# A change to a kernel

A Trainium2 kernel in raw Bass. Each change is traced through the code before it is run; then its result is given, and at the end why.

## The inputs

From the reference program:

~~~python
D_MODEL = 1024
BATCH = 1
SEQ = 256
DEPTH = 2
CHUNK = 64
Q_BLOCK = 128
HEAD_DIM = 64
N_HEADS_DIFF = 4
N_HEADS_SB = 4
N_HEADS_FOX = 4
DIFF_VDIM = 2 * HEAD_DIM
WIDTH_DIFF = N_HEADS_DIFF * DIFF_VDIM
WIDTH_SB = N_HEADS_SB * HEAD_DIM
WIDTH_FOX = N_HEADS_FOX * HEAD_DIM
N_BRANCH = 3
ROPE_THETA = 10000.0
N_EXPERTS = 8
TOP_K = 2
D_FF = 3584
ALPHA = (2 * DEPTH) ** 0.25
BETA = (8 * DEPTH) ** -0.25
N_DENSE = (DEPTH + 1) // 2
N_MOE = DEPTH // 2
SPLIT_SIZES = (
    N_HEADS_DIFF * 2 * HEAD_DIM,
    N_HEADS_DIFF * 2 * HEAD_DIM,
    WIDTH_DIFF,
    WIDTH_SB, WIDTH_SB, WIDTH_SB,
    WIDTH_FOX, WIDTH_FOX, WIDTH_FOX,
    N_HEADS_FOX,
    N_BRANCH * D_MODEL,
)
N_IN = sum(SPLIT_SIZES)
kernel_name = "hybrid_diff_stickbreak_fox_moe_deepnorm"
~~~

The reference program's inputs, by name, type and shape:

~~~text
x: float32 [1, 256, 1024]
ln_in_g: float32 [1024]
ln_in_b: float32 [1024]
w_in: float32 [2, 1024, 6148]
b_forget: float32 [2, 4]
lam_q1: float32 [2, 64]
lam_k1: float32 [2, 64]
lam_q2: float32 [2, 64]
lam_k2: float32 [2, 64]
diff_norm_g: float32 [2, 128]
w_up_diff: float32 [2, 512, 1024]
w_up_sb: float32 [2, 256, 1024]
w_up_fox: float32 [2, 256, 1024]
w_out: float32 [2, 1024, 1024]
ln_mix_g: float32 [2, 1024]
ln_mix_b: float32 [2, 1024]
ln_ffn_g: float32 [2, 1024]
ln_ffn_b: float32 [2, 1024]
w_gate_dense: float32 [1, 1024, 3584]
w_up_dense: float32 [1, 1024, 3584]
w_down_dense: float32 [1, 3584, 1024]
w_router: float32 [1, 1024, 8]
b_router: float32 [1, 8]
w_gate_moe: float32 [1, 8, 1024, 3584]
w_up_moe: float32 [1, 8, 1024, 3584]
w_down_moe: float32 [1, 8, 3584, 1024]
~~~

## The kernel

This version passes the check below. Parts that the changes do not touch are left out, as marked.

~~~python
import math
from collections import namedtuple
from contextlib import ExitStack
import numpy as np
import concourse.bass as bass
from concourse import mybir
F32 = mybir.dt.float32
F32R = mybir.dt.float32r
I32 = mybir.dt.int32
ALU = mybir.AluOpType
ACT = mybir.ActivationFunctionType
AX = mybir.AxisListType.X
P = 128
D = 1024
SEQ = 256
DEPTH = 2
TILES = SEQ // P
KT = D // P
CHUNK = 64
HD = 64
N_EXP = 8
# ... lines 22 to 33 left out
SLOTS_A, SLOTS = 7, 16
# ... lines 35 to 39 left out
SEQUENCE = [("F", 0), ("S", 1), ("G", 0), ("S", 2), ("B", 3), ("S", 4), ("B", 5), ("S", 6), ("S", 7)]
STATIC_ITEMS = len(SEQUENCE) - 1
# ... lines 42 to 46 left out
OVER, TWICE = 5, 2 * N_EXP
# ... lines 48 to 63 left out
JOB = [(0, 0, 2), (0, 1, 3), (1, 0, 4), (1, 1, 5)]
# ... lines 65 to 68 left out
COLS = {}
# ... lines 70 to 74 left out
    COLS[_name] = (N_CONST, N_CONST + _n)
# ... lines 76 to 154 left out
def slot_of(g):
    if g < MOE_BASE:
        return g % SLOTS_A
    if g >= LOOP_BASE:
        g = LOOP_BASE - SLOTS + (g - LOOP_BASE) % LOOP_SLOTS
    k = (g - MOE_BASE) % SLOTS
    return (MOE_BASE + k) % 8 if k < 8 else k
SLOT_USES = {}
PREVIOUS_IN_SLOT = {}
for _g in range(LOOP_BASE + ITEM_UNITS):
    _before = [x for x in range(_g) if slot_of(x) == slot_of(_g)][-1:]
    PREVIOUS_IN_SLOT[_g] = _before[0] if _before else None
    SLOT_USES[_g] = 1 + (SLOT_USES[_before[0]] if _before else 0)
USES_PER_ITEM = ITEM_UNITS // LOOP_SLOTS
PAIR_USES = {}
for _g in range(MOE_BASE, LOOP_BASE + ITEM_UNITS, 2):
# ... lines 171 to 177 stand in the diff
HI_SLOT = {_g: _q % HRING if _g < MOE_BASE else (2, 3, 1)[(_q - FULL_MIX) % MOE_HRING]
           for _q, _g in enumerate(FULL_UNITS)}
HI_BEFORE = {_g: ([x for x in FULL_UNITS[:_q] if HI_SLOT[x] == HI_SLOT[_g]] or [None])[-1]
             for _q, _g in enumerate(FULL_UNITS)}
HI_LAST = [max(x for x in FULL_UNITS if x < MOE_BASE and HI_SLOT[x] == s) for s in range(HRING)]
for _g, _hk in F_PART.items():
    HI_BEFORE[_g] = ([x for x in F_PART if x < _g and F_PART[x] == _hk] or [None])[-1]
def build(nc, x, consts, ln_in, w_mix, b_forget, lam_qk, diff_g,
          ln_mix, ln_ffn, w_router, b_router, w_item, out):
    with ExitStack() as ctx:
        cursor = [18 * 1024]
# ... lines 189 to 201 stand in the diff
        lo_a = at("lo_a", [P, SLOTS_A + 1, 2048], F32R, ring_a_at)
        w_hi_at = cursor[0]
        w_hi = place("w_hi", [P, HRING, 2048], F32R)
        h = place("h", [P, TILES, D])
        act_at = cursor[0]
        act_hi = place("act_hi", [P, KT, SEQ], F32R)
        act_lo = place("act_lo", [P, KT, SEQ], F32R)
        cat = place("cat", [P, TILES, D])
        small = place("small", [P, 64])
# ... lines 211 to 217 stand in the diff
        prob_even = place("prob_even", [P, 2048])
        prob_odd = place("prob_odd", [P, 1024])
        sb_tmp = place("sb_tmp", [P, 1024])
        wT = place("wT", [P, 2, 4, P])
        qkT_at = cursor[0]
# ... lines 223 to 228 left out
        ln_gb = at("ln_gb", [P, 2, D], F32, p_at)
        hd_hi = at("hd_hi", [P, KT, SEQ], F32R, qkT_at)
        hd_lo = at("hd_lo", [P, KT, SEQ], F32R, qkT_at + KT * SEQ * 4)
        cursor[0] = gates_at
# ... lines 233 to 240 left out
        x_rt = at("x_rt", [P, KT, SEQ], F32, act_at)
        cursor[0] = act_at
        x_hi = place("x_hi", [P, KT, P], F32R)
        x_lo = place("x_lo", [P, KT, P], F32R)
        hidT_at = cursor[0]
        hid_hi = place("hid_hi", [P, KT, P], F32R)
        hid_lo = place("hid_lo", [P, KT, P], F32R)
# ... lines 248 to 260 stand in the diff
        assert cursor[0] <= ring_b_at, (cursor[0], ring_b_at)
        assert ln_at + 8192 <= ring_b_at + 8192, (ln_at, ring_b_at)
        def place_in_b(slot):
            return 14 - slot + 2 * (slot % 2)
        def raw(slot):
            return raw_a[:, slot, :] if slot <= SLOTS_A else raw_b[:, place_in_b(slot), :]
# ... lines 267 to 269 left out
        def w_lo(slot):
            return lo_a[:, slot, :] if slot <= SLOTS_A else lo_b[:, place_in_b(slot), :]
        def w_upper(g):
            return f_hi[:, F_PART[g], :] if g in F_PART else w_hi[:, HI_SLOT[g], :]
# ... lines 274 to 276 left out
        ident = c("ident")
# ... lines 278 to 307 left out
        mv = kept(TILES * 2).rearrange("p (t m) -> p t m", t=TILES)
        bst = kept(TILES * 12).rearrange("p (t c m) -> p t c m", t=TILES, c=2)
        rv = kept(4)
        idle = kept(1)
        rr = kept(4)
        rn = kept(4)
# ... lines 314 to 332 left out
        at_pos = route(N_EXP * N_EXP).rearrange("p (a b) -> p a b", a=N_EXP)
        vals = route(6 * N_EXP).rearrange("p (r e) -> p r e", r=6)
        rkm = vals[:, 0:2, :]
# ... lines 336 to 338 left out
        item_rk = tab[:, 0:2, :]
# ... lines 340 to 351 left out
        ps = ctx.enter_context(nc.psum_tensor("ps", [P, 8, 512], F32))
        def sem(name):
            return ctx.enter_context(nc.semaphore(name))
        s_raw = [sem(f"raw_loaded_{s}") for s in range(SLOTS_A)]
        s_pair = [sem(f"pair_loaded_{s}") for s in range(SLOTS // 2)]
        s_last = sem("last_unit_loaded")
        s_hi = sem("hi_split")
        s_lo = sem("lo_split")
        s_used = sem("unit_used")
        s_cst = sem("const_loaded")
        s_par = sem("params_loaded")
        s_x = [sem(f"x_loaded_{t}") for t in range(TILES)]
        s_id = sem("ident_loaded")
# ... lines 365 to 368 left out
        s_h = sem("h_ready")
        s_tp = sem("transposed")
        s_tph = sem("transposed_hi")
        s_tpl = sem("transposed_lo")
        s_y = sem("first_tile_summed")
        s_rv = sem("variance_ready")
# ... lines 375 to 430 left out
        s_dV = sem("down_lo")
# ... lines 432 to 436 left out
        s_dch = sem("vector_chain")
# ... lines 438 to 449 left out
        def arrival(g):
            if g < MOE_BASE:
                return s_raw[slot_of(g)], 16 * SLOT_USES[g]
            return s_pair[slot_of(g) // 2], 16 * PAIR_USES[g]
        class Item:
            def __init__(self, i, turn=None):
                self.turn = turn
                self.big = BIG[i]
                self.n = i if turn is None else turn + i
                kind, position = SEQUENCE[i]
                self.col = position if turn is None else turn + position
                self.size = ITEM_SIZE[kind]
                self.of = LAYOUT[kind]
                self.bigs = bigs_before(i)
                self.smalls = i - self.bigs if turn is None else turn + (i - self.bigs)
                self.at = ITEM_AT[i]
            def unit(self, k):
                return self.at + k if self.turn is None else self.turn * ITEM_UNITS + (self.at + k)
            def split(self, k):
                return SPLIT_INDEX[self.at + k]
            def arrival(self, k):
                semaphore, n = arrival(self.at + k)
                if self.turn is None:
                    return semaphore, n
                if k == ITEM_UNITS - 1:
                    return s_last, self.turn * 16 + 16
                return semaphore, self.turn * (16 * USES_PER_ITEM) + n
            def hi_slot(self, k):
                return HI_SLOT[self.at + k]
            def hi_free(self, k):
                return HI_BEFORE[self.at + k] + 1
            def next_banks(self):
                return (0, 1) if self.big else (1, 3)
            def next_split(self):
                return Item(self.n + 1) if not self.big and self.x_big() else None
            def split_from(self):
                return 3 if self.turn is None and self.n and Item(self.n - 1).next_split() else 0
            def next_col(self):
                return SEQUENCE[self.n + 1][1] if self.turn is None else self.col + 1
            def x_big(self):
                return self.turn is None and BIG[self.n + 1]
# ... lines 491 to 512 left out
        def _(sp):
            def load(g, src):
                slot, before = slot_of(g), PREVIOUS_IN_SLOT[g]
                if before is not None:
                    sp.wait_ge(s_used, before + 1)
                sp.dma_start(raw(slot)[:, 0:src.shape[-1]], src).then_inc(s_raw[slot], 16)
            def load_pair(g, src):
                slot, before = slot_of(g), PREVIOUS_IN_SLOT[g + 1]
                if before is not None:
                    sp.wait_ge(s_used, before + 1)
                elif slot <= SLOTS_A:
                    sp.wait_ge(s_used, HI_LAST[0] + 1)
                else:
                    sp.wait_ge(s_used, MOE_BASE)
                    if slot == SLOTS - 2:
                        sp.wait_ge(s_lnd, 2 * DEPTH)
                sp.dma_start(raw_pair(slot), src).then_inc(s_pair[slot // 2], 16)
# ... lines 530 to 540 stand in the diff
                for k in range(0 if l else 4, MIX_UNITS):
                    load(MIX_BASE[l] + k, w_mix[l, k, :, 0:mix_words(k)])
                if l == 0:
                    for k in range(ITEM_UNITS):
# ... lines 545 to 560 left out
            with sp.Fori(0, n) as j:
                e = sp.value_load(itab[0:1, bass.ds(j + SEQUENCE[STATIC_ITEMS][1], 1)], min_val=0, max_val=N_EXP - 1)
                for k in range(0, ITEM_UNITS - 2, 2):
                    slot = slot_of(LOOP_BASE + k)
                    hold(sp, s_used, j * ITEM_UNITS + (LOOP_BASE + k + 1 - LOOP_SLOTS + 1))
                    sp.dma_start(raw_pair(slot), w_item[bass.ds(e + 1, 1), k // 2].rearrange("a p n -> p (a n)")).then_inc(s_pair[slot // 2], 16)
# ... lines 567 to 569 left out
                for half, landed in enumerate((s_pair[slot // 2], s_last)):
                    src = w_item[bass.ds(e + 1, 1), k // 2, :, 2048 * half:2048 * half + 2048]
                    sp.dma_start(raw(slot + half), src.rearrange("a p n -> p (a n)")).then_inc(landed, 16)
            for t in range(TILES):
                for half in range(2):
                    cols = slice(512 * half, 512 * half + 512)
                    sp.wait_ge(s_h, norm_done(2 * DEPTH, t, half))
                    sp.dma_start(out[0, t * P:t * P + P, cols], h[:, t, cols]).then_inc(s_out, 16)
# ... lines 578 to 583 stand in the diff
            pool.dma_start(diffg2, diff_g.rearrange("(o l) f -> o l f", o=1).to_broadcast([P, DEPTH, P])).then_inc(s_par, 16)
            pool.dma_start(b_rt, b_router.to_broadcast([P, N_EXP])).then_inc(s_par, 16)
            pool.dma_start(w_rt[:], w_router[0].rearrange("(k p) e -> p k e", p=P)).then_inc(s_par, 16)
            for l in range(DEPTH):
                pool.wait_ge(s_tpl, l * 16 + 8)
                pool.dma_start(ln_gb[:], ln_mix[l:l + 1].to_broadcast([P, 2, D])).then_inc(s_gb, 16)
                pool.wait_ge(s_gm, l * 6 + 2)
                for t in range(TILES):
                    nc.gpsimd.tensor_tensor(cat[:, t, 0:512], gates[:, t, 0, 0:512], gates[:, t, 1, 0:512], ALU.add).then_inc(s_pch, 1)
                if l == 0:
                    pool.wait_ge(s_lnd, 2)
                    pool.dma_start(ln_gb[:], ln_ffn[l:l + 1].to_broadcast([P, 2, D])).then_inc(s_gb, 16)
            pool.wait_ge(s_used, LOOP_BASE)
            pool.dma_start(ln_gb_last[:], ln_ffn[DEPTH - 1:DEPTH].to_broadcast([P, 2, D])).then_inc(s_gbl, 16)
        @block.scalar
        def _(act):
            link_count = [0]
            def link(ins):
                link_count[0] += 1
                ins.then_inc(s_ach, 1)
                act.wait_ge(s_ach, link_count[0])
            def split(g, n=2048):
                slot = slot_of(g)
                act.wait_ge(*arrival(g))
                if HI_BEFORE[g] is not None:
                    act.wait_ge(s_used, HI_BEFORE[g] + 1)
                nc.scalar.activation(w_upper(g)[:, 0:n], raw(slot)[:, 0:n], ACT.Copy).then_inc(s_hi, 1)
            seeds = [0]
            def root(n):
                seeds[0] += 1
                act.wait_ge(s_rv, seeds[0])
                nc.scalar.activation(rr[:, 0:n], rv[:, 0:n], ACT.Sqrt).then_inc(s_rr, 1)
            def ready_root():
                nc.scalar.activation(idle, idle, ACT.Sqrt)
            def transposed_hi(job, hi, steps=range(4), layout=JOB):
                for step in steps:
                    t, half, bank = layout[step]
                    act.wait_ge(s_tp, job * 4 + (step + 1))
                    nc.scalar.activation(hi[:, 4 * half:4 * half + 4, t * P:t * P + P],
                                         ps[:, bank, :].rearrange("p (k n) -> p k n", k=4),
                                         ACT.Copy).then_inc(s_tph, 1)
            def router_copy(t):
                act.wait_ge(s_tp, 28 + 2 * t + 1)
                nc.scalar.activation(x_rt[:, 0:4, t * P:t * P + P], ps[:, LATE_JOB[2 * t][2], :].rearrange("p (k n) -> p k n", k=4),
                                     ACT.Copy).then_inc(s_rta, 1)
            def mixer(l):
# ... lines 630 to 644 left out
                for cc in range(6):
                    split(nb + 2 * cc + 3, words(2 * cc + 3))
                    split(nb + 2 * cc + 4, words(2 * cc + 4))
                    if cc >= 2:
                        act.wait_ge(s_used, nb + (2 * cc + 2))
# ... lines 650 to 671 left out
                def gates_copy(g):
                    act.wait_ge(s_used, nb + (U_GATE + 2 * g + 2))
# ... lines 674 to 700 left out
                def turned_copy(g):
                    for r in range(GROUPS[g][1] + 1):
                        bank = turned_bank(g, r)
                        act.wait_ge(s_wt, l * ROUNDS + (ROUNDS_BEFORE[g] + r + 1))
                        nc.scalar.activation(wT[:, bank - 6, :, :], ps[:, bank, :].rearrange("p (h n) -> p h n", h=4),
                                             ACT.Copy).then_inc(s_wte, 1)
                def heads_copy(g):
# ... lines 708 to 710 left out
                    nc.scalar.activation(cat[:, t, CAT_OFF[kind]:CAT_OFF[kind] + width], ps[:, heads_bank(g), 0:width],
                                         ACT.Copy).then_inc(s_pve, 1)
# ... lines 713 to 716 left out
                for g in range(1, 5):
                    exps_first(g)
                    split(nb + U_GATE + 2 * g + 3, words(U_GATE + 2 * g + 3))
                    if g >= 2:
# ... lines 721 to 732 stand in the diff
                exps(5)
                heads_copy(3)
                transposed_hi(l * 4 + 1, hd_hi, (0, 1), HEADS_JOB)
                turned_copy(4)
                turned_copy(5)
                root(4)
# ... lines 739 to 768 left out
            def dense():
# ... lines 770 to 772 left out
                def sigmoid(f):
                    act.wait_ge(s_used, DENSE_BASE + (6 * f if f else 2))
# ... lines 775 to 777 left out
                def hidden_hi(f):
                    act.wait_ge(s_dtr, f + 1)
                    nc.scalar.activation(dhid_hi[:, f % 2].rearrange("p t b n -> p t (b n)"), ps[:, 2:4, :], ACT.Copy).then_inc(s_dth, 1)
# ... lines 781 to 801 left out
            def copy_down_hi(it):
                act.wait_ge(s_used, it.unit(it.size))
                for half in range(2):
                    nc.scalar.activation(d_hi[:, 512 * half:512 * half + 512], ps[:, 4 + half, :], ACT.Copy).then_inc(s_dA, 1)
            def copy_tokens(n, big, banks):
                for b in range(2):
                    act.wait_ge(s_ga, n * 2 + (b + 1))
                    bank = banks[b]
                    if big:
                        nc.scalar.activation(x_hi[:, 4 * b:4 * b + 4, :], ps[:, bank, :].rearrange("p (k n) -> p k n", k=4),
                                             ACT.Copy).then_inc(s_xh, 1)
                    else:
                        nc.scalar.activation(x_small[:, 4 * b:4 * b + 4, :], ps[:, bank, 0:256].rearrange("p (k n) -> p k n", k=4),
                                             ACT.Copy).then_inc(s_xh, 1)
            def item(it, before=None, split_from=0):
                def splits(first, last, of=it):
                    for k in range(first, last + 1):
# ... lines 819 to 821 left out
                        act.wait_ge(*of.arrival(k))
                        act.wait_ge(s_used, of.hi_free(k))
                        nc.scalar.activation(w_hi[:, of.hi_slot(k), :], raw(slot), ACT.Copy).then_inc(s_hi, 1)
                def sigmoid(g):
                    act.wait_ge(s_used, it.unit(it.of.gate[g] + it.of.units[g]))
# ... lines 827 to 834 left out
                def hidden_copy(g):
                    act.wait_ge(s_tr, it.n * 4 + (g + 1))
                    n = it.of.width[g] // P
                    if it.big:
                        nc.scalar.activation(hid_hi[:, 0:n, :].rearrange("p b n -> p (b n)"), sums(6, n * P), ACT.Copy).then_inc(s_th, 1)
                    else:
                        nc.scalar.activation(hidT[:, 0:n // 2, :].rearrange("p b n -> p (b n)"),
                                             ps[:, 6, 0:n // 2 * P], ACT.Copy).then_inc(s_th, 1)
# ... lines 843 to 852 left out
                nc.scalar.activation(scat[:], ps[:, 4, 0:TILES * P].rearrange("p (t n) -> p t n", t=TILES),
                                     ACT.Copy).then_inc(s_sTe, 1)
# ... lines 855 to 866 left out
                    hidden_copy(3)
                    copy_tokens(it.n + 1, it.x_big(), it.next_banks())
                else:
# ... lines 870 to 882 stand in the diff
            dense()
            mixer(1)
            act.wait_ge(s_rd, 1)
            nc.scalar.activation(ee, dd, ACT.Exp).then_inc(s_re, 1)
            copy_tokens(0, True, FIRST_BANKS)
            nc.scalar.activation(cat[:], h[:], ACT.Copy, scale=ALPHA).then_inc(s_res, 1)
            item(Item(0), None, 3)
# ... lines 890 to 900 left out
        def _(dve):
            link_count = [0]
            def link(ins):
                link_count[0] += 1
                ins.then_inc(s_dch, 1)
                dve.wait_ge(s_dch, link_count[0])
            def split(g, n=2048):
                slot = slot_of(g)
                dve.wait_ge(s_hi, SPLIT_INDEX[g] + 1)
                nc.vector.tensor_tensor(w_lo(slot)[:, 0:n], raw(slot)[:, 0:n],
                                        w_upper(g)[:, 0:n].bitcast(F32), ALU.subtract).then_inc(s_lo, 1)
            seeds = [0]
            def refine(n, out_ap):
                seeds[0] += 1
                dve.wait_ge(s_rr, seeds[0])
                link(nc.vector.reciprocal(rr[:, 0:n], rr[:, 0:n]))
                link(nc.vector.tensor_tensor(rn[:, 0:n], rr[:, 0:n], rr[:, 0:n], ALU.mult))
                link(nc.vector.tensor_tensor(rn[:, 0:n], rn[:, 0:n], rv[:, 0:n], ALU.mult))
                link(nc.vector.tensor_scalar(rn[:, 0:n], rn[:, 0:n], -0.5, 1.5, ALU.mult, ALU.add))
                link(nc.vector.tensor_tensor(out_ap, rn[:, 0:n], rr[:, 0:n], ALU.mult))
            def statistics(src, t, b):
                link(nc.vector.bn_stats(bst[:, t, b, :], src[:, t, 512 * b:512 * b + 512]))
            def normalise(src, t, gb):
                link(nc.vector.bn_aggr(mv[:, t, :], bst[:, t].rearrange("p c m -> p (c m)")))
                nc.vector.tensor_scalar(rv[:, 0:1], mv[:, t, 1:2], 1e-5, None, ALU.add).then_inc(s_rv, 1)
                halves = [slice(0, 512), slice(512, 1024)]
                for cols in halves:
                    ins = nc.vector.scalar_tensor_tensor(h[:, t, cols], src[:, t, cols], mv[:, t, 0:1], gb[:, 0, cols],
                                                         ALU.subtract, ALU.mult)
                link(ins)
                refine(1, rn[:, 0:1])
                for cols in halves:
                    nc.vector.scalar_tensor_tensor(h[:, t, cols], h[:, t, cols], rn[:, 0:1], gb[:, 1, cols],
                                                   ALU.mult, ALU.add).then_inc(s_h, 1)
            def norm(n, src, gb, params, arrive, turned=None, between=None, behind=None):
# ... lines 936 to 953 left out
                dve.wait_ge(s_h, norm_done(n, TILES - 1, 1))
# ... lines 955 to 961 left out
            def transposed_lo(job, hi, lo, steps=range(4), layout=JOB):
                for step in steps:
                    t, half, bank = layout[step]
                    dve.wait_ge(s_tph, job * 4 + (step + 1))
                    part = (slice(None), slice(4 * half, 4 * half + 4), slice(t * P, t * P + P))
                    nc.vector.tensor_tensor(lo[part], ps[:, bank, :].rearrange("p (k n) -> p k n", k=4),
                                            hi[part].bitcast(F32), ALU.subtract).then_inc(s_tpl, 1)
            def mixer(l):
# ... lines 970 to 1003 left out
                nc.vector.tensor_tensor_scan(f_row, f_l, f_l, 0.0, ALU.add, ALU.min).then_inc(s_Fr, 1)
# ... lines 1005 to 1007 left out
                def group_first(g):
# ... lines 1009 to 1015 left out
                    def halves(a):
# ... lines 1017 to 1022 left out
                    if kind == "sb":
# ... lines 1024 to 1035 left out
                        nc.vector.tensor_tensor(u3, u3, mask3, ALU.add).then_inc(s_ei, 1)
# ... lines 1037 to 1066 left out
                def rms(g, meanwhile=None):
# ... lines 1068 to 1073 left out
                    nc.vector.tensor_scalar(rv[:, 0:4], rv[:, 0:4], 1.0 / P, 1e-6, ALU.mult, ALU.add).then_inc(s_rv, 1)
# ... lines 1075 to 1078 left out
                    nc.vector.tensor_tensor(o3, o3, diffg.unsqueeze(1).to_broadcast([P, 4, P]), ALU.mult).then_inc(s_rms, 1)
                split(nb + U_GATE + 3)
                group_first(0)
                dve.wait_ge(s_F, l + 1)
                nc.vector.tensor_copy(f_col, ps[:, 7, 0:TILES * NF].rearrange("p (t f) -> p t f", t=TILES)).then_inc(s_Fc, 1)
                group_last(0)
                split(nb + U_GATE + 4)
                for g in range(1, 5):
# ... lines 1087 to 1096 stand in the diff
                split(nb + U_UP + 2, words(U_UP + 2))
                transposed_lo(l * 4 + 1, hd_hi, hd_lo, (2, 3), HEADS_JOB)
                def gated(cc, b):
                    dve.wait_ge(s_used, nb + (U_UP + 3 * cc + b + 1))
# ... lines 1101 to 1109 left out
                for t in range(TILES):
                    dve.wait_ge(s_pch, l * 2 + (t + 1))
                    m = cat[:, t, 0:512]
                    nc.vector.tensor_tensor(m, m, gates[:, t, 2, 0:512], ALU.add).then_inc(s_mrg, 1)
# ... lines 1114 to 1120 left out
                for t in range(TILES):
                    m = cat[:, t, 512:1024]
                    nc.vector.tensor_tensor(m, gates[:, t, 0, 512:1024], gates[:, t, 1, 512:1024], ALU.add).then_inc(s_half, 1)
                for t in range(TILES):
                    m = cat[:, t, 512:1024]
                    dve.wait_ge(s_half, l * 2 + (t + 1))
                    nc.vector.tensor_tensor(m, m, gates[:, t, 2, 512:1024], ALU.add).then_inc(s_mrg, 1)
# ... lines 1128 to 1147 left out
            def dense():
# ... lines 1149 to 1151 left out
                def gate_silu(f):
                    dve.wait_ge(s_dsig, f + 1)
                    nc.vector.tensor_tensor(d_sig[:], ps[:, 0:2, :], d_sig[:], ALU.mult).then_inc(s_dgs, 1)
                def hidden(f):
                    dve.wait_ge(s_used, DENSE_BASE + (6 * f + 2 if f else 4))
# ... lines 1157 to 1159 left out
                    nc.vector.tensor_tensor(d_hid[:], ps[:, 2:4, :], d_sig[:], ALU.mult).then_inc(s_dhd, 1)
                def hidden_lo(f):
                    dve.wait_ge(s_dth, f + 1)
                    nc.vector.tensor_tensor(dhid_lo[:, f % 2].rearrange("p t b n -> p t (b n)"), ps[:, 2:4, :],
                                            dhid_hi[:, f % 2].rearrange("p t b n -> p t (b n)").bitcast(F32), ALU.subtract).then_inc(s_dtl, 1)
# ... lines 1165 to 1189 left out
            def copy_down_lo(it):
                for half in range(2):
                    cols = slice(512 * half, 512 * half + 512)
# ... lines 1193 to 1215 left out
            def item(it, before=None, split_from=0, lists=None):
                def splits(first, last, of=it):
                    for k in range(first, last + 1):
# ... lines 1219 to 1222 left out
                        nc.vector.tensor_tensor(w_lo(slot), raw(slot), w_hi[:, of.hi_slot(k), :].bitcast(F32),
                                                ALU.subtract).then_inc(s_lo, 1)
                def gate_silu(g):
                    dve.wait_ge(s_sig, it.n * 4 + (g + 1))
                    if it.big:
                        n = it.of.width[g]
                        nc.vector.tensor_tensor(sig[:, 0:n], sums(0, n), sig[:, 0:n], ALU.mult).then_inc(s_gs, 1)
                    else:
                        n = it.of.width[g] // 2
                        nc.vector.tensor_tensor(sig[:, 0:n], ps[:, 0, 0:n], sig[:, 0:n], ALU.mult).then_inc(s_gs, 1)
                def hidden(g):
                    dve.wait_ge(s_used, it.unit(it.of.up[g] + it.of.units[g]))
                    dve.wait_ge(s_gs, it.n * 4 + (g + 1))
                    dve.wait_ge(s_tr, it.n * 4 + g)
                    if it.big:
                        n = it.of.width[g]
                        nc.vector.tensor_tensor(hid[:, 0:n], sums(2, n), sig[:, 0:n], ALU.mult).then_inc(s_hd, 1)
                    else:
                        n = it.of.width[g] // 2
                        nc.vector.tensor_tensor(hid[:, 0:n], ps[:, 2, 0:n], sig[:, 0:n], ALU.mult).then_inc(s_hd, 1)
                def hidden_lo(g):
                    if it.big:
                        n = it.of.width[g] // P
                        dve.wait_ge(s_th, it.n * 4 + (g + 1))
                        nc.vector.tensor_tensor(hid_lo[:, 0:n, :].rearrange("p b n -> p (b n)"),
                                                sums(6, n * P),
                                                hid_hi[:, 0:n, :].rearrange("p b n -> p (b n)").bitcast(F32), ALU.subtract).then_inc(s_tl, 1)
# ... lines 1250 to 1303 left out
                splits_to(16)
                hidden_lo(3)
                if it.x_big():
# ... lines 1307 to 1325 stand in the diff
            dve.wait_ge(s_cst, 16)
            mixer(0)
            dense()
# ... lines 1329 to 1351 left out
            nc.vector.tensor_reduce(dd.rearrange("p t e -> p (t e)"), ahead, AX, ALU.add).then_inc(s_rd, 1)
# ... lines 1353 to 1363 left out
            def numbers():
                each = prod[:, 0:N_EXP * N_EXP].rearrange("p (a b) -> p a b", a=N_EXP)
# ... lines 1366 to 1373 left out
            def weights():
                dve.wait_ge(s_re, 1)
                link(nc.vector.tensor_scalar(w1, ee, 1.0, None, ALU.add))
                link(nc.vector.reciprocal(w1, w1))
                link(nc.vector.tensor_tensor(w2, w1, ee, ALU.mult))
                nc.vector.tensor_tensor(oh1, oh1, wide(w1), ALU.mult)
                link(nc.vector.tensor_tensor(oh2, oh2, wide(w2), ALU.mult))
                link(nc.vector.tensor_tensor(cwe, oh1, oh2, ALU.add))
            def by_position():
                e688 = [P, 6, N_EXP, N_EXP]
# ... lines 1384 to 1389 stand in the diff
                nc.vector.tensor_tensor(ov2.rearrange("p (i e) -> p i e", i=2), ov.unsqueeze(1).to_broadcast(e28), caps, ALU.is_gt)
                halves = over_vals.rearrange("p r (i e) -> p r i e", i=2)
                nc.vector.tensor_tensor(halves[:, 0:2], item_rk[:, :, 0:N_EXP].unsqueeze(2).to_broadcast([P, 2, 2, N_EXP]),
                                        caps.unsqueeze(1).to_broadcast([P, 2, 2, N_EXP]), ALU.subtract)
                link(nc.vector.tensor_copy(halves[:, 2:5], tab[:, 2:5, 0:N_EXP].unsqueeze(2).to_broadcast([P, 3, 2, N_EXP])))
                link(nc.vector.tensor_tensor_scan(inc, ov2, ov2, 0.0, ALU.add, ALU.max))
                link(nc.vector.tensor_tensor(exc, inc, ov2, ALU.subtract))
            def overflow_items():
                o4 = [P, OVER, TWICE]
                link(nc.vector.tensor_tensor(osel, exc.unsqueeze(1).to_broadcast(o4), c("overj").unsqueeze(2).to_broadcast(o4), ALU.is_equal))
                link(nc.vector.tensor_tensor(osel, osel, ov2.unsqueeze(1).to_broadcast(o4), ALU.mult))
                o5 = [P, 5, OVER, TWICE]
                each = prod[:, 0:5 * OVER * TWICE].rearrange("p (r a b) -> p r a b", r=5, a=OVER)
                link(nc.vector.tensor_tensor(each, osel.unsqueeze(1).to_broadcast(o5), over_vals.unsqueeze(2).to_broadcast(o5), ALU.mult))
# ... lines 1404 to 1411 stand in the diff
            with dve.Fori(0, n_loop) as j:
                item(Item(STATIC_ITEMS, j), Item(STATIC_ITEMS - 1, j))
            last = Item(STATIC_ITEMS - 1, n_loop)
# ... lines 1415 to 1420 left out
        def _(pe):
            def product(dst, xh, xl, wh, wl, start, stop):
                nc.tensor.matmul(dst, xh, wh, start=start, stop=False)
                nc.tensor.matmul(dst, xh, wl, start=False, stop=False)
                return nc.tensor.matmul(dst, xl, wh, start=False, stop=stop)
            def parts(g):
                return w_upper(g), w_lo(slot_of(g))
            def unit(g, banks, kts, width, hi, lo, first, last):
                pe.wait_ge(s_lo, SPLIT_INDEX[g] + 1)
                for t, bank in enumerate(banks):
                    ins = unit_tile(g, t, bank, kts, width, hi, lo, first, last)
                ins.then_inc(s_used, 1)
            def unit_tile(g, t, bank, kts, width, hi, lo, first, last):
                wh, wl = parts(g)
                for j, kt in enumerate(kts):
                    ins = product(ps[:, bank, 0:width], hi[:, kt, t * P:t * P + P], lo[:, kt, t * P:t * P + P],
                                  wh[:, j * width:(j + 1) * width], wl[:, j * width:(j + 1) * width],
                                  first and j == 0, last and j == len(kts) - 1)
                return ins
# ... lines 1440 to 1447 left out
            def keep_warm(n, bank):
                for i in range(n):
                    nc.tensor.matmul(ps[:, bank, i % 4 * P:i % 4 * P + P], ident, ident, start=True, stop=True)
            def turn_norm(norm, t, layout=JOB):
                transposes(lambda t, half: pe.wait_ge(s_h, norm_done(norm, t, half)), h, (2 * t, 2 * t + 1), layout)
            def first_units(norm, turned, g, layout=JOB, warm=(3, 3, 8)):
                keep_warm(warm[0], 7 if layout is LATE_JOB else 1)
                for t in range(TILES):
                    turn_norm(norm, t, layout)
                    keep_warm(warm[1 + t], t)
                    for hk in range(2):
                        if t == 0:
                            pe.wait_ge(s_lo, SPLIT_INDEX[g + hk] + 1)
                        pe.wait_ge(s_tpl, turned + 2 * t + hk + 1)
# ... lines 1462 to 1467 stand in the diff
                    pe.wait_ge(s_rope, l * 4 + 2 * j + 2)
                    if j:
                        pe.wait_ge(s_qte, l * 2 + j)
                    for t in range(TILES):
                        for b in range(4):
                            ins = nc.tensor.transpose(ps[:, 4 + t, b * P:b * P + P],
                                                      q_stage[:, j, t, b * P:b * P + P], ident)
                    ins.then_inc(s_qt, 1)
                def unit_pair(cc, parts_of):
                    g = nb + 2 * cc
                    pe.wait_ge(s_lo, SPLIT_INDEX[g + 1] + 1)
                    for c0, t, bank, o in parts_of:
                        for kt in range(KT):
                            wh, wl = parts(g + kt // 4)
                            a = kt % 4 * 512 + c0
                            dst = ps[:, bank, o:o + 256]
                            if t is None:
                                ins = product(dst, wh[:, a:a + P], wl[:, a:a + P], act_hi[:, kt, :], act_lo[:, kt, :],
                                              kt == 0, kt == KT - 1)
                            else:
# ... lines 1488 to 1494 stand in the diff
                    if cc in (4, 5):
                        pe.wait_ge(s_qev, l * 4 + (cc - 3))
                    b = 2 * (cc % 2)
                    turned = [(P * k, None, b + k // 2, 256 * (k % 2)) for k in range(4)]
                    if 0 < cc < 3:
                        for hk in range(2):
                            unit(nb + 2 * cc + hk, (b, b + 1), range(4 * hk, 4 * hk + 4), 512, act_hi, act_lo, hk == 0, hk == 1)
# ... lines 1502 to 1509 left out
                for hk in range(2):
                    g = nb + U_F + hk
                    pe.wait_ge(s_lo, SPLIT_INDEX[g] + 1)
                    wh, wl = parts(g)
# ... lines 1514 to 1517 left out
                    ins.then_inc(s_used, 1)
# ... lines 1519 to 1651 left out
            def dense():
# ... lines 1653 to 1665 left out
                def down_unit(f, u, tiles):
                    g = down_of(f) + u
                    pe.wait_ge(s_lo, SPLIT_INDEX[g] + 1)
                    wh, wl = parts(g)
# ... lines 1670 to 1717 left out
            def scatter(n):
                pe.wait_ge(s_sTe, n + 1)
                pe.wait_ge(s_dV, n * 2 + 2)
                for q, bank in enumerate(SCATTER_BANKS):
                    t, half = q // 2, q % 2
                    cols = slice(512 * half, 512 * half + 512)
                    nc.tensor.matmul(ps[:, bank, :], scat[:, t, :], d_hi[:, cols], start=True, stop=False)
                    nc.tensor.matmul(ps[:, bank, :], scat[:, t, :], d_lo[:, cols], start=False, stop=True).then_inc(s_cb, 1)
            def item(it, before=None):
                def project(g, first, bank, second_half=None):
                    units, width = it.of.units[g], it.of.width[g]
                    n, cols = KT // units, min(512, width)
                    for u in range(units):
# ... lines 1731 to 1734 left out
                        if it.big:
                            pe.wait_ge(s_lo, it.split(k) + 1)
                            wh, wl = w_hi[:, it.hi_slot(k), :], w_lo(slot)
# ... lines 1738 to 1757 left out
                def down(g):
# ... lines 1759 to 1763 left out
                    for u in range(it.of.units[g]):
                        k = it.of.down[g] + u
                        slot = slot_of(it.at + k)
                        if it.big:
                            pe.wait_ge(s_lo, it.split(k) + 1)
                            wh, wl = w_hi[:, it.hi_slot(k), :], w_lo(slot)
                        else:
                            pe.wait_ge(*it.arrival(k))
# ... lines 1772 to 1784 left out
                        ins.then_inc(s_used, 1)
# ... lines 1786 to 1824 left out
            pe.wait_ge(s_id, 16)
# ... lines 1826 to 1829 left out
            for t in range(TILES):
                turn_norm(3, t, LATE_JOB)
                pe.wait_ge(s_rta, t + 1)
                pe.wait_ge(s_rtv, t + 1)
                for kt in range(KT):
                    ins = nc.tensor.matmul(ps[:, t, 0:N_EXP], x_rt[:, kt, t * P:t * P + P], w_rt[:, kt, :],
# ... lines 1836 to 1842 stand in the diff
                nc.tensor.matmul(ps[:, 6, N_EXP:2 * N_EXP], tri[:, k, P:2 * P], sel[:, k, :], start=(k == 0), stop=(k == TILES - 1))
            for k in range(TILES):
                ins = nc.tensor.matmul(ps[:, 7, 0:N_EXP], tri[:, 0, P:2 * P], sel[:, k, :], start=(k == 0), stop=(k == TILES - 1))
            ins.then_inc(s_rk, 1)
            keep_warm(8, 2)
# ... lines 1848 to 1888 left out
~~~

## The check

Each version is built for the chip and then run in the instruction-level simulator with its race detector on. The run must end, and the outputs must be finite and agree with the reference within bounds. A version can fail by a data race, a semaphore race, a deadlock, NaN or inf, wrong values, a read of memory that it has not written, or a refusal by the build. The simulator fills memory that was never written with NaN and refuses most reads of bytes that still belong to an earlier tile.

## Change 1, to the kernel above

~~~diff
--- before.py
+++ after.py
@@ -171,7 +171,8 @@
     PAIR_USES[_g] = PAIR_USES[_g + 1] = 1 + sum(slot_of(x) == slot_of(_g) for x in range(MOE_BASE, _g, 2))
 SPLIT_UNITS = [g for g in range(LOOP_BASE + ITEM_UNITS)
                if g < MOE_BASE or SEQUENCE[max(i for i, a in enumerate(ITEM_AT) if a <= g)][0] != "S"]
-SPLIT_INDEX = {_g: _q for _q, _g in enumerate(SPLIT_UNITS)}
+PIECES = 4
+SPLIT_INDEX = {_g: _q + PIECES - 1 for _q, _g in enumerate(SPLIT_UNITS)}
 F_PART = {_b + U_F + _hk: _hk for _b in MIX_BASE for _hk in range(2)}
 FULL_UNITS = [g for g in SPLIT_UNITS if g not in F_PART]
 FULL_MIX = MOE_BASE - len(F_PART)
@@ -189,13 +190,13 @@
         def at(name, shape, dt, offset):
             return nc.alloc_sbuf_tensor_at(name, shape, dt, offset=offset)
         def size(shape):
-            return (int(np.prod(shape[1:])) * 4 + 127) // 128 * 128
+            return (int(np.prod(shape[1:])) * 4 + 31) // 32 * 32
         def place(name, shape, dt=F32):
             offset = cursor[0]
             cursor[0] += size(shape)
             return at(name, shape, dt, offset)
         top = 229344
-        ring_b_at = (top - (SLOTS - SLOTS_A - 1) * 8192) // 128 * 128
+        ring_b_at = (top - (SLOTS - SLOTS_A - 1) * 8192) // 64 * 64
         ring_a_at = cursor[0]
         cursor[0] += SLOTS_A * 8192
         raw_a = at("raw_a", [P, SLOTS_A + 1, 2048], F32, ring_a_at)
@@ -211,7 +212,7 @@
         f_hi = place("f_hi", [P, 2, 4 * NF], F32R)
         cst_at = cursor[0]
         cst = place("cst", [P, N_CONST])
-        shared_at = (cst_at + COLS["mfox"][0] * 4 + 127) // 128 * 128
+        shared_at = (cst_at + COLS["mfox"][0] * 4 + 31) // 32 * 32
         small_mix = place("small_mix", [P, SMALL_MIX])
         p_at = cursor[0]
         ln_at = p_at
@@ -248,13 +249,14 @@
         hidT = at("hidT", [P, 4, P], F32, hidT_at)
         cursor[0] = shared_at
         rt = place("rt", [P, RT])
+        sig_at = cursor[0]
         sig = place("sig", [P, 1024])
         hid_at = cursor[0]
         hid = place("hid", [P, 1024])
         d_at = cursor[0]
         d_hi = place("d_hi", [P, D], F32R)
         d_lo = at("d_lo", [P, D], F32R, hid_at)
-        prod = at("prod", [P, 5 * OVER * TWICE], F32, d_at)
+        prod = at("prod", [P, 5 * OVER * TWICE], F32, sig_at + 512 * 4)
         scat = place("scat", [P, TILES, P], F32R)
         gath = place("gath", [P, TILES, P])
         x_small = at("x_small", [P, KT, 64], F32, cst_at + COLS["tri"][0] * 4)
@@ -530,11 +532,10 @@
             def first_load(k):
                 load(k, w_mix[0, k, :, 0:mix_words(k)])
             sp.dma_start(h[:, 0, :], x[0, 0:P]).then_inc(s_x[0], 16)
+            sp.dma_start(ident, consts[:, 0:P]).then_inc(s_id, 16)
+            sp.dma_start(h[:, 1, :], x[0, P:2 * P]).then_inc(s_x[1], 16)
             sp.dma_start(ln_gb[:], ln_in.rearrange("(o m) d -> o m d", o=1).to_broadcast([P, 2, D])).then_inc(s_gbf, 16)
-            sp.dma_start(ident, consts[:, 0:P]).then_inc(s_id, 16)
-            first_load(0)
-            sp.dma_start(h[:, 1, :], x[0, P:2 * P]).then_inc(s_x[1], 16)
-            for k in range(1, 4):
+            for k in range(4):
                 first_load(k)
             sp.dma_start(cst[:, P:N_CONST], consts[:, P:N_CONST]).then_inc(s_cst, 16)
             for l in range(DEPTH):
@@ -578,6 +579,7 @@
             sp.wait_ge(s_out, 16 * 2 * TILES)
         @block.gpsimd
         def _(pool):
+            pool.wait_ge(s_raw[3], 16)
             pool.dma_start(lamq, lam_qk.rearrange("(o l) m d -> o l m d", o=1).to_broadcast([P, DEPTH, 4, HD])).then_inc(s_par, 16)
             for l in range(DEPTH):
                 pool.dma_start(bfc[:, l:l + 1], b_forget[l:l + 1].rearrange("o f -> f o")).then_inc(s_par, 16)
@@ -721,12 +723,15 @@
                         heads_copy(g - 2)
                     if GROUPS[g][0] == "sb":
                         gates_copy(g)
+                        if g == 1:
+                            turned_copy(0)
                         exps(g)
                     else:
                         exps(g)
                         gates_copy(g)
                     split(nb + U_GATE + 2 * g + 4, words(U_GATE + 2 * g + 4))
-                    turned_copy(g - 1)
+                    if g > 1:
+                        turned_copy(g - 1)
                     if g == 2:
                         root(4)
                 split(nb + U_UP + 1, words(U_UP + 1))
@@ -870,13 +875,20 @@
                     copy_tokens(it.n + 1, it.x_big(), it.next_banks())
                     hidden_copy(3)
                     splits(0, 2, it.next_split())
+            def first_split(piece):
+                cols = slice(512 * piece, 512 * piece + 512)
+                act.wait_ge(*arrival(0))
+                nc.scalar.activation(w_upper(0)[:, cols], raw(slot_of(0))[:, cols], ACT.Copy).then_inc(s_hi, 1)
             act.wait_ge(s_idle, 1)
             ready_root()
-            root(1)
-            split(0)
-            transposed_hi(0, act_hi, (0, 1))
+            root(TILES)
+            transposed_hi(0, act_hi, (0,))
+            first_split(0)
+            first_split(1)
+            transposed_hi(0, act_hi, (1,))
+            first_split(2)
+            first_split(3)
             split(1)
-            root(1)
             transposed_hi(0, act_hi, (2, 3))
             split(2)
             mixer(0)
@@ -1087,10 +1099,11 @@
                     group_first(g)
                     split(nb + U_GATE + 2 * g + 3, words(U_GATE + 2 * g + 3))
                     group_last(g)
+                    if g == 4:
+                        group_first(5)
                     split(nb + U_GATE + 2 * g + 4, words(U_GATE + 2 * g + 4))
                     if g == 2:
                         rms(0)
-                group_first(5)
                 split(nb + U_UP + 1, words(U_UP + 1))
                 group_last(5)
                 rms(3, lambda: transposed_lo(l * 4 + 1, hd_hi, hd_lo, (0, 1), HEADS_JOB))
@@ -1307,19 +1320,39 @@
                     tokens_lo(it.n + 1, it.next_banks())
                     splits(0, 2, it.next_split())
             nc.vector.memset(idle, 1.0).then_inc(s_idle, 1)
-            for b in range(2):
-                dve.wait_ge(s_x[0], 16)
-                statistics(h, 0, b)
+            def first_split(piece):
+                cols = slice(512 * piece, 512 * piece + 512)
+                dve.wait_ge(s_hi, piece + 1)
+                nc.vector.tensor_tensor(w_lo(slot_of(0))[:, cols], raw(slot_of(0))[:, cols],
+                                        w_upper(0)[:, cols].bitcast(F32), ALU.subtract).then_inc(s_lo, 1)
+            def first_normalise(t):
+                halves = [slice(0, 512), slice(512, 1024)]
+                for cols in halves:
+                    ins = nc.vector.scalar_tensor_tensor(h[:, t, cols], h[:, t, cols], mv[:, t, 0:1], ln_gb[:, 0, cols],
+                                                         ALU.subtract, ALU.mult)
+                link(ins)
+                for cols in halves:
+                    nc.vector.scalar_tensor_tensor(h[:, t, cols], h[:, t, cols], rn[:, t:t + 1], ln_gb[:, 1, cols],
+                                                   ALU.mult, ALU.add).then_inc(s_h, 1)
+            for t in range(TILES):
+                dve.wait_ge(s_x[t], 16)
+                for b in range(2):
+                    statistics(h, t, b)
+                link(nc.vector.bn_aggr(mv[:, t, :], bst[:, t].rearrange("p c m -> p (c m)")))
+            nc.vector.tensor_scalar(rv[:, 0:TILES], mv[:, :, 1], 1e-5, None, ALU.add).then_inc(s_rv, 1)
+            refine(TILES, rn[:, 0:TILES])
             dve.wait_ge(s_gbf, 16)
-            normalise(h, 0, ln_gb)
-            split(0)
-            transposed_lo(0, act_hi, act_lo, (0, 1))
-            for b in range(2):
-                dve.wait_ge(s_x[1], 16)
-                statistics(h, 1, b)
-            normalise(h, 1, ln_gb)
+            first_normalise(0)
+            transposed_lo(0, act_hi, act_lo, (0,))
+            first_split(0)
+            first_split(1)
+            transposed_lo(0, act_hi, act_lo, (1,))
+            first_split(2)
+            first_split(3)
+            first_normalise(1)
+            transposed_lo(0, act_hi, act_lo, (2,))
             split(1)
-            transposed_lo(0, act_hi, act_lo, (2, 3))
+            transposed_lo(0, act_hi, act_lo, (3,))
             dve.wait_ge(s_h, norm_done(0, TILES - 1, 1))
             dve.sem_inc(s_lnd, 1)
             split(2)
@@ -1384,6 +1417,13 @@
                 each = prod[:, 0:6 * N_EXP * N_EXP].rearrange("p (r a b) -> p r a b", r=6, a=N_EXP)
                 link(nc.vector.tensor_tensor(each, at_pos.unsqueeze(1).to_broadcast(e688), vals.unsqueeze(2).to_broadcast(e688), ALU.mult))
                 link(nc.vector.tensor_reduce(tab[:, :, 0:N_EXP], each, AX, ALU.add))
+            def second_ranks():
+                each = prod[:, 0:TILES * N_EXP].rearrange("p (t e) -> p t e", t=TILES)
+                link(nc.vector.tensor_tensor(each, at_pos[:, 1:2, :].to_broadcast([P, TILES, N_EXP]), rkm, ALU.mult))
+                link(nc.vector.tensor_reduce(item_rk[:, :, 1:2].rearrange("p t o -> p (t o)"), each, AX, ALU.add))
+            def tables():
+                weights()
+                by_position()
             def overflow():
                 e28 = [P, 2, N_EXP]
                 caps = c("caps").rearrange("p (i e) -> p i e", i=2)
@@ -1404,8 +1444,9 @@
                 link(nc.vector.tensor_reduce(tab[:, 0:5, N_EXP:POSITIONS], each, AX, ALU.add))
                 link(nc.vector.tensor_copy(itab[:, N_EXP:POSITIONS + 1], ftab[:, N_EXP:POSITIONS + 1]))
                 nc.vector.tensor_scalar(itab[:, 0:1], inc[:, TWICE - 1:TWICE], 1.0, None, ALU.add).then_inc(s_tab, 1)
-            item(Item(0), None, 3, (weights, None, by_position, overflow, overflow_items))
-            for i in range(1, STATIC_ITEMS):
+            item(Item(0), None, 3, (None, None, second_ranks, None, None))
+            item(Item(1), Item(0), Item(1).split_from(), (tables, None, overflow, overflow_items, None))
+            for i in range(2, STATIC_ITEMS):
                 item(Item(i), Item(i - 1), Item(i).split_from())
             hold(dve, s_tab, 2)
             n_loop = dve.value_load(itab[0:1, 0:1], min_val=1, max_val=1 + OVER)
@@ -1462,6 +1503,24 @@
                         ins = unit_tile(g + hk, t, t, range(4 * hk, 4 * hk + 4), 512, act_hi, act_lo, hk == 0, hk == 1)
                         if t == TILES - 1:
                             ins.then_inc(s_used, 1)
+            def very_first_units():
+                keep_warm(16, 1)
+                turn_norm(0, 0)
+                keep_warm(4, 1)
+                pe.wait_ge(s_tpl, 1)
+                for piece in range(PIECES):
+                    pe.wait_ge(s_lo, piece + 1)
+                    wh, wl = (a[:, 512 * piece:512 * piece + 512] for a in parts(0))
+                    product(ps[:, 0, :], act_hi[:, piece, 0:P], act_lo[:, piece, 0:P], wh, wl, piece == 0, False)
+                keep_warm(6, 1)
+                turn_norm(0, 1)
+                keep_warm(4, 1)
+                pe.wait_ge(s_tpl, 3)
+                unit_tile(0, 1, 1, range(0, 4), 512, act_hi, act_lo, True, False).then_inc(s_used, 1)
+                pe.wait_ge(s_lo, SPLIT_INDEX[1] + 1)
+                unit_tile(1, 0, 0, range(4, 8), 512, act_hi, act_lo, False, True)
+                pe.wait_ge(s_tpl, 4)
+                unit_tile(1, 1, 1, range(4, 8), 512, act_hi, act_lo, False, True).then_inc(s_used, 1)
             def mixer(l):
                 nb = MIX_BASE[l]
                 def qk_transposes(j):
@@ -1488,7 +1547,10 @@
                                 ins = product(dst, act_hi[:, kt, t * P:t * P + P], act_lo[:, kt, t * P:t * P + P],
                                               wh[:, a:a + 256], wl[:, a:a + 256], kt == 0, kt == KT - 1)
                     ins.then_inc(s_used, 2)
-                first_units(2 * l, l * 16, nb)
+                if l:
+                    first_units(2 * l, l * 16, nb)
+                else:
+                    very_first_units()
                 for cc in range(6):
                     if cc in (2, 3):
                         pe.wait_ge(s_rope, l * 4 + 2 * (cc - 1))
@@ -1836,7 +1898,7 @@
                                            start=kt == 0, stop=kt == KT - 1)
                 if t == TILES - 1:
                     ins.then_inc(s_lg, 1)
-                keep_warm((6, 8)[t], 2)
+                keep_warm((14, 8)[t], 2)
             pe.wait_ge(s_sel, 1)
             nc.tensor.matmul(ps[:, 6, 0:N_EXP], tri[:, 0, 0:P], sel[:, 0, :], start=True, stop=True)
             for k in range(TILES):
~~~

### Trace

1. The hunks, in order.
 - `SPLIT_INDEX` shifts by `PIECES - 1` = 3 (waits on `s_hi`, `s_lo`).
 - Padding goes from 128 to 32 bytes, and `ring_b_at` and `shared_at` are rounded more finely.
 - `prod` moves from `d_at` to `sig_at + 2048`.
 - SP reorders the first loads (`s_x`, `s_id`, `s_gbf`, `s_raw`).
 - GpSimd gains `wait_ge(s_raw[3], 16)`.
 - ACT takes `turned_copy(0)` earlier in g = 1 (banks 6 and up, `wT`).
 - ACT start: one `root(TILES)`, and unit 0 split in four pieces.
 - DVE takes `group_first(5)` before the split of unit `U_GATE + 12`.
 - DVE start: statistics of both tiles, one refine, pieces.
 - DVE gains `second_ranks` and `tables`, and the work lists of items 0 and 1 change.
 - PE gains `very_first_units` for layer 0 (banks 0 to 5).
 - PE router `keep_warm` rises from 6 to 14 on bank 2.

2. Do the split counts agree? ACT increments `s_hi` four times for unit 0, then once for unit 1. `SPLIT_INDEX[0]` is 3, so its full wait is 4; `SPLIT_INDEX[1]` is 4, wait 5; unit 2 waits for 6. DVE increments `s_lo` in the same pattern. A middle unit at old index q is preceded by q + 3 increments and gives q + 4, which the shifted wait names. `FULL_UNITS` is enumerated separately, so `HI_SLOT` stays unchanged. Consistent to the last split unit.

3. Space. `top` - 8 * 8192 = 163808. Rounded to 64 this is 163776; rounded to 128 it was 163712. The ring ends at 163776 + 65536 = 229312, below 229344 and below 224 KiB = 229376. Lower regions only lose padding and the ring start rises by 64 bytes. All offsets stay multiples of 4, which satisfies the element alignment rule of the Trainium skill's SBUF page. The `cursor[0] <= ring_b_at` assertion gets looser. `shared_at` still starts at or above the `mfox` column, so constants below it survive.

4. Start of DVE. For t = 0 and 1 it waits `s_x[t]`, makes two linked statistics and a linked `bn_aggr`. Then `rv[:, 0:2]` from `mv[:, :, 1]` ([P, 2]) increments `s_rv` to 1. ACT `root(2)` waits for 1 and raises `s_rr` to 1; `refine(2, ...)` waits for 1. Both `seeds` lists advance once, so later roots match. The last link of `refine` makes `rn` complete before `first_normalise`, and `rn[:, 1:2]` and `mv[:, 1]` are not written until tile 1 uses them. `ln_gb` is guarded by `s_gbf`.

5. Could the start deadlock?
 - DVE after tile 0: lo step 0 (`s_tph` 1), pieces 0 and 1 (`s_hi` 1, 2), lo step 1 (`s_tph` 2), pieces 2 and 3, tile 1 normalised, lo step 2 (`s_tph` 3), split 1 (`s_hi` 5), lo step 3.
 - ACT: hi step 0 (`s_tp` 1), pieces 0 and 1, hi step 1 (`s_tp` 2), pieces 2 and 3, split 1, hi steps 2 and 3.
 - PE: transposes of tile 0, `s_tpl` 1, pieces with `s_lo` 1 to 4, then transposes of tile 1.
 PE needs nothing of tile 1 before piece 3, and DVE normalises tile 1 without PE. ACT reaches step 2 after split 1, which needs only its load. No cycle.

6. Data of the first units. Piece p reads `act_hi[:, p, 0:P]`, kt 0 to 3, all from step 0, so `s_tpl` >= 1 suffices. `unit_tile(0, 1, 1, ...)` needs tile 1 half 0, step 2: `s_tpl` 3. `unit_tile(1, 0, 0, ...)` needs step 1, covered by 3. `unit_tile(1, 1, 1, ...)` waits for 4. Bank 0 gets start at piece 0 only; the last product there is in unit 1 with stop. Warmups with start=True go to bank 1, before its group opens, so by the Trainium skill's PSUM page they clear no bits of bank 0. `s_used` gains 1 and 1, total 2, as before. Steps use banks 2 to 5, while PE accumulates in 0 and 1. `ident` is guarded by `s_id` earlier.

7. Are the in-place pieces a race? `w_lo` shares the ring address with raw. DVE writes columns 512p to 512p + 511 after `s_hi` p + 1, and ACT reads other columns by then. Closed by the wait.

8. The new Pool wait: `s_raw[3]` first reaches 16 by unit 3. Slot 3's next load is unit 10, issued after `s_used` >= 4, hence after unit 3 landed. Only the first load can meet 16, and SP's first loads wait for nothing from Pool. Consumers of Pool's parameters wait on `s_par`.

9. `turned_copy(0)` in g = 1: it waits for `s_wt` of group 0. DVE finished `group_last(0)` before g = 1. The question is whether PE needs `exps(1)` or the ACT split of unit `U_GATE + 6` before turning group 0. That PE order is left out. The copy's wait and increment go along with it and group order 0, 1, 2 is unchanged, so counts hold. No printed line gives a cycle.

10. `group_first(5)` before the DVE split of `U_GATE + 12`: a hang could come from PE placing the group 5 scores behind that unit, or from ACT withholding something until that DVE split. ACT's own split of that unit needs only `s_used` and the load. The PE order is left out, so this stays a risk, not a finding.

11. `prod` in `sig`: 5 * 5 * 16 = 400 floats, 1600 bytes, so `sig` floats 512 to 911, inside 1024. The largest reading, 6 * 64 = 384, fits. Small items use `width[g] // 2`, at most 512, so floats 0 to 511: item 1 is "S", and `tables`, `overflow` and `overflow_items` do not meet its sigmoid. Item 0 is big and uses `sig[:, 0:n]` with `n = it.of.width[g]`. `second_ranks` sits at list place 2. The call place and `width` are left out. Leaving `d_at` also avoids item 0's `copy_down_hi`, which may run during item 1.

12. Are rank columns ready? `second_ranks` multiplies position 1 of `at_pos` by `rkm`, [P, 2, 8], and reduces to [P, 2] in `item_rk[:, :, 1:2]`, the column item 1 needs, at the list place where `by_position` formerly stood. The merge of a strided dimension with one of size 1 keeps a single stride. `tables` then fills every column before `overflow`, in order on DVE with links. Weights for item 0's scatter now come in item 1; `item(Item(1), Item(0), ...)` suggests that the weights of `before` are used there, but that line is left out. `s_tab` still reaches 2 before the loop, with no printed need for it in item 1.

13. The router warmups write bank 2 where six did already; eight more add no new bank or wait.

14. Forecast: printed counts, banks and addresses close. The riskiest new access is `prod` inside `sig` during big item 0, closed for small items by `n = it.of.width[g] // 2` and for item 0 left open, since the call place and `width` are left out. The two moved mixer calls leave an unseen chance of deadlock. A pass is the likelier result.

Verdict before the run: it passes the check (chance of passing: 75 in 100).

### Result

The version passed the check. It also gave the right result on a Trainium2 chip.

## Why change 1 passed

A near version failed with a data race:

~~~text
RaceCondition: Single-core race (core 0)
READ(d_hi_87) without proper synchronization with prior op WRITE(prod_89) which is DVE instruction #567, but this READ is only synchronized with DVE instructions through #560.
Prior Instruction I-4009 : DVE TensorTensor wait:S[vector_chain]>=200 out=[dt.float32@prod_89_set:[[400, 128], [1, 384]]] in=[dt.float32@rt_84_set+104:[[824, 128], [0, 6], [1, 64]], dt.float32@rt_84_set+168:[[824, 128], [8, 6], [0, 8], [1, 8]]] op=AluOpType.mult  update:S[vector_chain]++1
[cut]
~~~

From that version to this one:

~~~diff
--- before.py
+++ after.py
@@ -250,4 +250,5 @@
         cursor[0] = shared_at
         rt = place("rt", [P, RT])
+        sig_at = cursor[0]
         sig = place("sig", [P, 1024])
         hid_at = cursor[0]
@@ -256,5 +257,5 @@
         d_hi = place("d_hi", [P, D], F32R)
         d_lo = at("d_lo", [P, D], F32R, hid_at)
-        prod = at("prod", [P, 5 * OVER * TWICE], F32, d_at)
+        prod = at("prod", [P, 5 * OVER * TWICE], F32, sig_at + 512 * 4)
         scat = place("scat", [P, TILES, P], F32R)
         gath = place("gath", [P, TILES, P])
~~~

The weak place is the scratch of the routing tables. `by_position` moved from item 0's list to `tables` in item 1's list. By then `d_hi` can hold item 0's down result: `copy_down_hi` writes it, and `scatter` reads it on the tensor engine after `s_dV`. That wait cannot cover a later Vector write, and nothing printed holds such a write back until the read is done.

The near version kept `prod` at `d_at`. Its message names a `prod` write of 384 floats (6 * 8 * 8, so `by_position`) and a read of `d_hi` synchronised with the Vector engine only through #560, not #567. The reader is likely a `scatter` matmul; the message gives no engine. `link` orders only the Vector engine's own chain.

The line that prevents it is `prod = at("prod", ..., sig_at + 512 * 4)`. `prod` then takes floats 512 to 911 of `sig`, and a small item uses at most `width[g] // 2`, 512 floats. In the original kernel `prod` also lay on `d_hi`, but its work ran in item 0's list, likely before any down result existed.

The rule is that bytes of an aliased buffer that another engine reads may be rewritten only after a wait that covers its last read. It comes from the message and the code.

The trace in hindsight. The forecast was right. Step 11 decided it, by placing `prod` in the half of `sig` that small items leave free and seeing that `d_at` would meet item 0's down result. It named only `copy_down_hi` and missed the `d_hi` read in `scatter`.

Step 12 is false in "fills every column before `overflow`": `by_position` writes `tab[:, :, 0:N_EXP]`, 8 columns; `overflow_items` fills the rest up to `POSITIONS`. Step 11 is false in calling 6 * 64 = 384 the largest reading of `prod`: `overflow_items` views all 5 * 5 * 16 = 400 floats, which still fit in floats 512 to 911.

Steps 9 and 10 left the tensor engine's mixer order open, step 11 left the call place and `width` of item 0 open, and step 12 guessed where item 0's weights are used. The pass shows no deadlock, no race in `sig` and sound values in the simulator; the chip run also gave the right result.

To carry over. When work that uses an aliased scratch buffer moves to a later item, list every reader and writer of the bytes beneath it in that item, including another engine's reads left over from the item before, and find the wait or the disjoint range that separates them.
